# A change to a kernel

A Trainium2 kernel in Tile for eight cores. Each change is traced through the code before it is run; then its result is given, and at the end why.

## The inputs

From the reference program:

~~~python
D_MODEL = 1024
BATCH = 1
SEQ = 2048
DEPTH = 1
HEAD_DIM = 64
N_Q_HEADS = 16
N_KV_HEADS = 4
GROUP = N_Q_HEADS // N_KV_HEADS
ATTN_WIDTH = N_Q_HEADS * HEAD_DIM
KV_WIDTH = N_KV_HEADS * HEAD_DIM
WINDOW = 128
BLOCK = 128
ROT_DIM = HEAD_DIM // 4
ROPE_THETA = 500000.0
NEG_INF = -1e30
LRU_WIDTH = 1024
LRU_BLOCKS = 16
LRU_BLOCK_W = LRU_WIDTH // LRU_BLOCKS
CONV_W = 4
LRU_C = 8.0
MIX_WIDTH = ATTN_WIDTH + LRU_WIDTH
IN_DIM = ATTN_WIDTH + 2 * KV_WIDTH + ATTN_WIDTH + 2 * LRU_WIDTH
SPLITS = tuple(np.cumsum([ATTN_WIDTH, KV_WIDTH, KV_WIDTH, ATTN_WIDTH, LRU_WIDTH]).tolist())
EPS = 1e-6
kernel_name = "hymba_swa_sink_rglru_hybrid"
_drawn_inputs = setup_float32
def setup_float32(seed: int = 0) -> dict:
    key = jax.random.key(0)
    ks = jax.random.split(key, 16)
    f32 = jnp.float32
    x = jax.random.normal(ks[0], (BATCH, SEQ, D_MODEL), f32)
    ln_gain = 1.0 + 0.02 * jax.random.normal(ks[1], (DEPTH, D_MODEL), f32)
    w_in = jax.random.normal(ks[2], (DEPTH, D_MODEL, IN_DIM), f32) * D_MODEL ** -0.5
    sinks = 0.5 * jax.random.normal(ks[3], (DEPTH, N_Q_HEADS), f32)
    conv_w = jax.random.normal(ks[4], (DEPTH, CONV_W, LRU_WIDTH), f32) * CONV_W ** -0.5
    conv_b = 0.02 * jax.random.normal(ks[5], (DEPTH, LRU_WIDTH), f32)
    w_rgate = jax.random.normal(ks[6], (DEPTH, LRU_BLOCKS, LRU_BLOCK_W, LRU_BLOCK_W), f32) * LRU_BLOCK_W ** -0.5
    b_rgate = 0.02 * jax.random.normal(ks[7], (DEPTH, LRU_WIDTH), f32)
    w_igate = jax.random.normal(ks[8], (DEPTH, LRU_BLOCKS, LRU_BLOCK_W, LRU_BLOCK_W), f32) * LRU_BLOCK_W ** -0.5
    b_igate = 0.02 * jax.random.normal(ks[9], (DEPTH, LRU_WIDTH), f32)
    a0 = jax.random.uniform(ks[10], (DEPTH, LRU_WIDTH), f32, 0.9, 0.999)
    sig = a0 ** (1.0 / LRU_C)
    lru_lambda = jnp.log(sig) - jnp.log1p(-sig)
    attn_out_gain = 1.0 + 0.02 * jax.random.normal(ks[11], (DEPTH, ATTN_WIDTH), f32)
    lru_out_gain = 1.0 + 0.02 * jax.random.normal(ks[12], (DEPTH, LRU_WIDTH), f32)
    w_out = jax.random.normal(ks[13], (DEPTH, MIX_WIDTH, D_MODEL), f32) * MIX_WIDTH ** -0.5
    final_gain = 1.0 + 0.02 * jax.random.normal(ks[14], (D_MODEL,), f32)
    return {"x": x, "ln_gain": ln_gain, "w_in": w_in, "sinks": sinks,
            "conv_w": conv_w, "conv_b": conv_b, "w_rgate": w_rgate, "b_rgate": b_rgate,
            "w_igate": w_igate, "b_igate": b_igate, "lru_lambda": lru_lambda,
            "attn_out_gain": attn_out_gain, "lru_out_gain": lru_out_gain,
            "w_out": w_out, "final_gain": final_gain}
def setup_float32(seed=0):
    import zlib
    import numpy as np
    out = dict(_drawn_inputs(seed))
    spreads = {}
    factors = {'sinks': 8.0,
     'b_rgate': 8.0,
     'b_igate': 8.0,
     'attn_out_gain': 5.649,
     'lru_out_gain': 5.897,
     'final_gain': 2.871}
    for name, (base, spread) in spreads.items():
        noise = np.random.default_rng([zlib.crc32(name.encode()), seed]).standard_normal(out[name].shape)
        drawn = base * np.exp(spread * noise) if base else spread * noise
        out[name] = __import__('jax').numpy.asarray(drawn.astype(out[name].dtype))
    for name, factor in factors.items():
        out[name] = (out[name] * factor).astype(out[name].dtype)
    return out
def setup_inputs():
    return {k: jnp.asarray(v).astype(jnp.bfloat16) for k, v in setup_float32(0).items()}
~~~

## The kernel

This version passes the check below.

~~~python
from contextlib import ExitStack
import numpy as np
import ml_dtypes
import concourse.bass as bass
import concourse.tile as tile
from concourse.libnrt import PhysicalAddress, get_dma_mask_from_physical, logical_to_physical_core_id
from concourse import mybir
from concourse.masks import make_identity
BF = mybir.dt.bfloat16
F32 = mybir.dt.float32
U16 = mybir.dt.uint16
U32 = mybir.dt.uint32
ACT = mybir.ActivationFunctionType
ALU = mybir.AluOpType
AX = mybir.AxisListType
PSUM = bass.MemoryType.PSUM
NC8 = 8
D = 1024
S = 2048
T = S // NC8
HALO = 128
W = T + HALO
KC = D // 128
QO, KO, VO, GO, XO, LO = 0, 1024, 1280, 1536, 2560, 3584
EPS = 1e-6
NEG = -1e30
BF_NP = ml_dtypes.bfloat16
def input_shard_spec():
    return {}
def _tables():
    pos = np.arange(S, dtype=np.float64)
    inv = 500000.0 ** (-np.arange(0, 16, 2, dtype=np.float64) / 16)
    ang = pos[None, :] * inv[:, None]
    c, s = np.cos(ang), np.sin(ang)
    C = np.ones((64, HALO + S))
    Sn = np.zeros((64, HALO + S))
    C[0:8, HALO:] = c
    C[8:16, HALO:] = c
    Sn[0:8, HALO:] = -s
    Sn[8:16, HALO:] = s
    C = np.concatenate([C, C], 0)
    Sn = np.concatenate([Sn, Sn], 0)
    P = np.zeros((128, 128))
    for b in (0, 64):
        for d in range(8):
            P[b + 8 + d, b + d] = 1.0
            P[b + d, b + 8 + d] = 1.0
    F = np.zeros((NC8, 128, 18), np.float32)
    for p in range(NC8):
        for r in range(NC8):
            F[p, :, r] = 1.0 if r < p else 0.0
            F[p, :, 8 + r] = 0.0 if (r < p) else 1.0
        F[p, :, 8] = 0.0
        F[p, :, 16] = 0.0 if p == 0 else 1.0
        F[p, :, 17] = NEG if p == 0 else 0.0
    return C.astype(BF_NP), Sn.astype(BF_NP), P.astype(BF_NP), F
def kernel(tc, ins, outs):
    nc = tc.nc
    out = outs[0]
    Cn, Sn, Pn, Fn = _tables()
    tC = nc.inline_tensor(Cn, name="tab_cos")
    tS = nc.inline_tensor(Sn, name="tab_sin")
    tP = nc.inline_tensor(Pn, name="tab_perm")
    tF = nc.inline_tensor(Fn, name="tab_flags")
    V, A, G, PE = nc.vector, nc.scalar, nc.gpsimd, nc.tensor
    win = ins["w_in"][0].rearrange("(k p) n -> p k n", p=128)
    wout = ins["w_out"][0].rearrange("(k p) n -> p k n", p=128)
    x = ins["x"][0]
    groups = [list(range(NC8))]
    with (
        tc.tile_pool(name="const", bufs=1) as cp,
        tc.tile_pool(name="work", bufs=1) as wp,
        tc.tile_pool(name="rot", bufs=2) as rp,
        tc.tile_pool(name="pmm", bufs=3, space=PSUM) as pmm,
        tc.tile_pool(name="ptp", bufs=1, space=PSUM) as ptp,
        ExitStack() as stk,
        tc.manual_schedule(engines={mybir.EngineType.PE, mybir.EngineType.Activation, mybir.EngineType.DVE,
                                    mybir.EngineType.Pool, mybir.EngineType.SP}),
    ):
        pxp = stk.enter_context(tc.tile_pool(name="pxp", bufs=4, space=PSUM))
        grow = cp.tile([8, 128], BF, name="grow")
        nc.sync.dma_start(out=grow[:], in_=ins["ln_gain"][0].rearrange("(c p) -> c p", p=128))
        pid = nc.sync.partition_id()
        xs = [cp.tile([128, D], BF, name=f"xs{t}") for t in range(3)]
        pida = nc.scalar.partition_id()
        nc.scalar.dma_start(out=xs[1][:], in_=x[bass.ds(pida * T, 128), :])
        nc.sync.dma_start(out=xs[2][:], in_=x[bass.ds(pid * T + 128, 128), :])
        nc.sync.dma_start(out=xs[0][:], in_=x[bass.ds((pid * T + (S - HALO)) % S, 128), :])
        NV = 64
        vrow = cp.tile([NV, 128], BF, name="vrow")
        off = {}
        o = 0
        rows = {}
        vrow2 = cp.tile([16, 128], BF, name="vrow2")
        for n, c in [("conv_b", 8), ("b_rgate", 8), ("b_igate", 8), ("lru_lambda", 8)]:
            off[n] = o
            o += c
        off["conv_w"] = o
        def row(eng, n):
            eng.dma_start(out=vrow[off[n]:off[n] + 8, :], in_=ins[n][0].rearrange("(c p) -> c p", p=128))
        warm = cp.tile([128, 512], BF, name="warm")
        V.memset(warm[:], 0.0)
        dummy = cp.tile([128, 2], F32, name="dummy")
        V.memset(dummy[:], 0.0)
        A.activation(dummy[:, 0:1], dummy[:, 1:2], ACT.Softplus)
        row(nc.scalar, "b_rgate")
        nc.scalar.dma_start(out=vrow[o:o + 32, :], in_=ins["conv_w"][0].rearrange("t (c p) -> (t c) p", p=128))
        flags = cp.tile([128, 18], F32, name="flags")
        nc.sync.dma_start(out=flags[:], in_=tF[bass.ds(pid, 1), :, :].rearrange("a p n -> (a p) n"))
        wx = cp.tile([128, KC, D], BF, name="wx")
        wlr = cp.tile([128, KC, D], BF, name="wlr")
        for t, c0, i in [(wx, XO, 0), (wx, XO, 1), (wlr, LO, 0), (wx, XO, 2), (wlr, LO, 1), (wx, XO, 3), (wlr, LO, 2), (wlr, LO, 3)]:
            nc.sync.dma_start(out=t[:, :, i * 256:(i + 1) * 256], in_=win[:, :, c0 + i * 256:c0 + (i + 1) * 256])
        wl = {}
        def load_w(name, c0, cols):
            t = cp.tile([128, KC, cols], BF, name="w_" + name)
            nc.sync.dma_start(out=t[:], in_=win[:, :, c0:c0 + cols])
            wl[name] = t
        cosT = cp.tile([128, W], BF, name="cosT")
        sinT = cp.tile([128, W], BF, name="sinT")
        nc.sync.dma_start(out=cosT[:], in_=tC[:, bass.ds(pid * T, W)])
        nc.sync.dma_start(out=sinT[:], in_=tS[:, bass.ds(pid * T, W)])
        load_w("kv", KO, 512)
        load_w("q0", QO, 512)
        for i in range(2):
            load_w(f"g{i}", GO + i * 512, 512)
        load_w("q1", QO + 512, 512)
        wo = cp.tile([128, 16, D], BF, name="wo")
        for i in range(4):
            j = (i + 2) % 4
            nc.sync.dma_start(out=wo[:, 4 * j:4 * j + 4, :], in_=wout[:, 4 * j:4 * j + 4, :])
        ident = cp.tile([128, 128], BF, name="ident")
        make_identity(nc, ident[:])
        wrb = cp.tile([128, KC, 128], BF, name="wrb")
        wib = cp.tile([128, KC, 128], BF, name="wib")
        V.memset(wrb[:], 0.0)
        V.memset(wib[:], 0.0)
        mtmp = cp.tile([128, 128], F32, name="mtmp")
        V.memset(mtmp[:], 1.0)
        mcur = cp.tile([128, 128], BF, name="mcur")
        V.memset(mcur[:], 1.0)
        mhalf = cp.tile([128, 4], F32, name="mhalf")
        V.memset(mhalf[:], -0.5)
        ones = cp.tile([128, 1], BF, name="ones")
        V.memset(ones[:], 1.0)
        row(nc.gpsimd, "lru_lambda")
        row(nc.gpsimd, "b_igate")
        row(nc.gpsimd, "conv_b")
        for t, n in ((wrb, "w_rgate"), (wib, "w_igate")):
            src = ins[n][0].rearrange("(c two) i d -> two i c d", two=2)
            nc.gpsimd.dma_start(out=t[0:64, :, 0:64], in_=src[0])
            nc.gpsimd.dma_start(out=t[64:128, :, 64:128], in_=src[1])
        pw = pxp.tile([128, 512], F32, name="x")
        def warmup(n):
            for i in range(n):
                PE.matmul(pw[:], warm[:, 128:256], warm[:], start=True, stop=True)
        warmup(6)
        def expand(dst, srcvec, n):
            V.tensor_copy(dst[:], srcvec.unsqueeze(2).to_broadcast([128, 8, n]))
        pv = ptp.tile([128, 8], BF, name="tp")
        PE.transpose(pv[:], grow[:], ident[0:8, 0:8])
        warmup(7)
        gln = cp.tile([128, KC, 128], BF, name="gln")
        expand(gln, pv[:], 128)
        hT = cp.tile([128, KC, W], BF, name="hT")
        ss = cp.tile([128, 3], F32, name="ss")
        rr = cp.tile([128, 3], F32, name="rr")
        phs = {}
        def n_sq(t, on_dve=False):
            junk = wp.tile([128, D], BF, name="a" if on_dve else "junk")
            if on_dve:
                V.scalar_tensor_tensor(junk[:], xs[t][:], 1.0, xs[t][:], ALU.mult, ALU.mult, accum_out=ss[:, t:t + 1])
            else:
                A.activation(junk[:], xs[t][:], ACT.Square, accum_out=ss[:, t:t + 1])
        def n_r(t):
            G.tensor_scalar(ss[:, t:t + 1], ss[:, t:t + 1], 1.0 / D, EPS, ALU.mult, ALU.add)
            G.tensor_tensor(rr[:, t:t + 1], ss[:, t:t + 1], mhalf[:, 0:1], ALU.pow)
            if t == 0:
                G.tensor_tensor(rr[:, 0:1], rr[:, 0:1], flags[:, 16:17], ALU.mult)
        def n_h(t):
            h = wp.tile([128, D], BF, name=("sq", "iu", "w2")[t])
            V.tensor_scalar(h[:], xs[t][:], rr[:, t:t + 1], None, ALU.mult)
            ph = pmm.tile([128, KC, 128], BF, name="mm")
            for k in range(KC):
                PE.transpose(ph[:, k, :], h[:, k * 128:(k + 1) * 128], ident[:])
            warmup(1)
            phs[t] = ph
        def n_e(t):
            V.tensor_tensor(hT[:, :, t * 128:(t + 1) * 128], phs[t][:], gln[:], ALU.mult)
        n_sq(1)
        n_sq(2)
        n_sq(0, True)
        n_r(1)
        n_r(2)
        n_r(0)
        n_h(1)
        n_h(2)
        n_e(1)
        n_h(0)
        n_e(2)
        n_e(0)
        nc.gpsimd.dma_start(out=vrow2[0:8, :], in_=ins["lru_out_gain"][0].rearrange("(c p) -> c p", p=128))
        nc.gpsimd.dma_start(out=vrow2[8:16, :], in_=ins["attn_out_gain"][0].rearrange("(c p) -> c p", p=128))
        perm = cp.tile([128, 128], BF, name="perm")
        nc.gpsimd.dma_start(out=perm[:], in_=tP[:, :])
        sinkb = cp.tile([128, 16], BF, name="sinkb")
        nc.gpsimd.dma_start(out=sinkb[:], in_=ins["sinks"][0].partition_broadcast(128))
        fgb = cp.tile([128, D], BF, name="fgb")
        nc.gpsimd.dma_start(out=fgb[:], in_=ins["final_gain"][:].partition_broadcast(128))
        selm = cp.tile([128, 128], U32, name="selm")
        G.affine_select(out=mtmp[:], in_=mtmp[:], compare_op=ALU.is_gt, fill=0.0, base=0,
                        pattern=[[1, 128]], channel_multiplier=-1)
        G.affine_select(out=mcur[:], in_=mcur[:], compare_op=ALU.is_ge, fill=0.0, base=0,
                        pattern=[[1, 128]], channel_multiplier=-1)
        pv = ptp.tile([128, NV], BF, name="tp")
        PE.transpose(pv[:], vrow[:], ident[0:NV, 0:NV])
        vec = cp.tile([128, NV], F32, name="vec")
        A.copy(vec[:], pv[:])
        def vc(name, i):
            return vec[:, off[name] + i: off[name] + i + 1]
        hbr = cp.tile([128, 16], F32, name="hbr")
        sp = cp.tile([128, 8], F32, name="sp")
        A.activation(sp[:], vec[:, off["lru_lambda"]:off["lru_lambda"] + 8], ACT.Softplus, scale=-1.0)
        chn = cp.tile([128, 8], F32, name="chn")
        chp = cp.tile([128, 8], F32, name="chp")
        G.tensor_scalar(hbr[:], vec[:, off["b_rgate"]:off["b_rgate"] + 16], 0.5, None, ALU.mult)
        G.tensor_scalar(chn[:], sp[:], -4.0, None, ALU.mult)
        G.tensor_scalar(chp[:], sp[:], 4.0, None, ALU.mult)
        u = wp.tile([128, KC, T], BF, name="u")
        a = wp.tile([128, KC, T], F32, name="a")
        w2 = wp.tile([128, KC, T], F32, name="w2")
        iu = wp.tile([128, KC, T], BF, name="iu")
        sr = wp.tile([128, KC], F32, name="sr")
        sgl = wp.tile([128, KC, T], BF, name="sgl")
        xp, cv, trs, ys, ats, gls, tis = {}, {}, {}, {}, {}, {}, {}
        def x_part(c, lo, hi):
            for k in range(KC):
                PE.matmul(xp[c][:, lo:hi], wx[:, k, c * 128:c * 128 + 128], hT[:, k, HALO - 3 + lo:HALO - 3 + hi],
                          start=k == 0, stop=k == KC - 1)
        def x_ident(c):
            cv[c] = rp.tile([128, T], F32, name="cv")
            A.activation(cv[c][:], xp[c][:, 0:T], ACT.Identity, bias=vc("conv_b", c), scale=vc("conv_w", c))
        def x_tap(c, tap):
            dst = u[:, c, :] if tap == 3 else cv[c][:]
            V.scalar_tensor_tensor(dst, xp[c][:, tap:tap + T], vc("conv_w", tap * 8 + c), cv[c][:], ALU.mult, ALU.add)
        def gates(c):
            pg = pmm.tile([128, 2, T], F32, name="mm")
            PE.matmul(pg[:, 0, :], wrb[:, c, :], u[:, c, :], start=True, stop=True)
            PE.matmul(pg[:, 1, :], wib[:, c, :], u[:, c, :], start=True, stop=True)
            tr = trs[c] = rp.tile([128, T], F32, name="tr")
            A.activation(tr[:], pg[:, 0, :], ACT.Tanh, bias=hbr[:, c:c + 1], scale=0.5, accum_out=sr[:, c:c + 1])
            ti = rp.tile([128, T], BF, name="ti")
            A.activation(ti[:], pg[:, 1, :], ACT.Tanh, bias=hbr[:, 8 + c:9 + c], scale=0.5)
            if c >= 6:
                tis[c] = ti
            else:
                G.tensor_tensor(iu[:, c, :], ti[:], u[:, c, :], ALU.mult)
                G.tensor_tensor(iu[:, c, :], iu[:, c, :], u[:, c, :], ALU.add)
        def log_a(c):
            if c % 2 == 0:
                ys[c // 2] = rp.tile([128, 2, T], F32, name="y")
            V.tensor_scalar(ys[c // 2][:, c % 2, :], trs[c][:], 1.0, chn[:, c:c + 1], ALU.add, ALU.mult)
        def decay(P):
            y = ys[P]
            c2 = slice(2 * P, 2 * P + 2)
            A.activation(a[:, c2, :], y[:], ACT.Exp)
            th = rp.tile([128, 2, T], F32, name="th")
            A.activation(th[:], y[:], ACT.Tanh, scale=-1.0)
            a2 = rp.tile([128, 2, T], F32, name="a2")
            (V if P == 3 else G).tensor_tensor(a2[:], a[:, c2, :], a[:, c2, :], ALU.mult)
            ats[P] = (a2, th)
        def one_m(P):
            a2, th = ats[P]
            V.scalar_tensor_tensor(w2[:, 2 * P:2 * P + 2, :], a2[:], 1.0, th[:], ALU.add, ALU.mult)
        def g_lru(c):
            if c % 2 == 0:
                gls[c // 2] = pmm.tile([128, 2, T], F32, name="mm")
            for k in range(KC):
                PE.matmul(gls[c // 2][:, c % 2, :], wlr[:, k, c * 128:c * 128 + 128], hT[:, k, HALO:W],
                          start=k == 0, stop=k == KC - 1)
            if c % 2:
                A.copy(sgl[:, c - 1:c + 1, :], gls[c // 2][:])
        carry = wp.tile([128, 2, KC], F32, name="carry")
        tot = wp.tile([128, KC], F32, name="tot")
        for c in range(KC + 2):
            if 0 <= c - 2 < KC:
                log_a(c - 2)
                if c - 2 in tis:
                    V.scalar_tensor_tensor(iu[:, c - 2, :], tis[c - 2][:], 1.0, u[:, c - 2, :], ALU.add, ALU.mult)
            if c >= 4 and c % 2 == 0:
                one_m((c - 4) // 2)
            if c < KC:
                if c == 0:
                    for j in (0, 1):
                        xp[j] = pxp.tile([128, 512], F32, name="x")
                        x_part(j, 3, 131)
                    for j in (0, 1):
                        x_part(j, 131, 259)
                    for j in (0, 1):
                        x_part(j, 0, 3)
                elif c > 1:
                    xp[c] = pxp.tile([128, 512], F32, name="x")
                    x_part(c, 0, T + 3)
                x_ident(c)
                for tap in (1, 2, 3):
                    x_tap(c, tap)
            if c == KC + 1:
                V.scalar_tensor_tensor(tot[:], sr[:], float(T), chn[:], ALU.add, ALU.mult)
            if c >= 3 and c % 2:
                decay((c - 3) // 2)
            if 1 <= c <= KC:
                g_lru(c - 1)
                gates(c - 1)
        A.activation(carry[:, 0, :], tot[:], ACT.Exp)
        qT = cp.tile([128, 8, T], BF, name="w_qT")
        qs = {}
        def q_mm(c2):
            pm = pmm.tile([128, 2, T], F32, name="mm")
            for j in range(2):
                c = c2 * 2 + j
                for k in range(KC):
                    PE.matmul(pm[:, j, :], wl[f"q{c // 4}"][:, k, (c % 4) * 128:(c % 4) * 128 + 128], hT[:, k, HALO:W],
                              start=k == 0, stop=k == KC - 1)
            qr = rp.tile([128, 2, T], BF, name="y")
            A.copy(qr[:], pm[:])
            qs[c2] = qr
        def q_rope(c2, now=True):
            qr = qs[c2]
            if c2 < 2:
                pp = pxp.tile([128, 512], F32, name="x")
            else:
                pp = pmm.tile([128, 512], F32, name="mm")
            PE.matmul(pp[:], perm[:], qr[:].rearrange("p j t -> p (j t)"), start=True, stop=True)
            cb = cosT[:, HALO:W].unsqueeze(1).to_broadcast([128, 2, T])
            sb = sinT[:, HALO:W].unsqueeze(1).to_broadcast([128, 2, T])
            t1 = rp.tile([128, 2, T], BF, name="th")
            G.tensor_tensor(t1[:], qr[:], cb, ALU.mult)
            def rest():
                t2 = rp.tile([128, 2, T], BF, name="a2")
                V.tensor_tensor(t2[:], pp[:].rearrange("p (j t) -> p j t", j=2), sb, ALU.mult)
                V.tensor_tensor(qT[:, c2 * 2: c2 * 2 + 2, :], t1[:], t2[:], ALU.add)
            if now:
                rest()
            qs[c2] = rest
        kT = wp.tile([128, 4, W], BF, name="kT")
        for g2 in range(2):
            pm = pxp.tile([128, 512], F32, name="x")
            for k in range(KC):
                PE.matmul(pm[:, 0:W], wl["kv"][:, k, g2 * 128:(g2 + 1) * 128], hT[:, k, :], start=k == 0, stop=k == KC - 1)
            kr = wp.tile([128, W], BF, name=f"kr{g2}")
            V.tensor_copy(kr[:], pm[:, 0:W])
            ys[g2] = kr
        one_m(3)
        uu = wp.tile([128, KC, T], BF, name="sq")
        for hf in range(2):
            s4 = slice(hf * 4, hf * 4 + 4)
            A.activation(uu[:, s4], w2[:, s4], ACT.Sqrt, scale=0.25)
        vv = wp.tile([128, 3, 4, 65], BF, name="vv")
        G.memset(vv[:, :, :, 64:65], 1.0)
        vps = []
        for t in range(3):
            pm = pxp.tile([128, 512], F32, name="x")
            vps.append(pm)
            for k in range(KC):
                PE.matmul(pm[:, 0:256], hT[:, k, t * 128:(t + 1) * 128], wl["kv"][:, k, 256:512],
                          start=k == 0, stop=k == KC - 1)
        pv2 = ptp.tile([128, 16], BF, name="tp")
        PE.transpose(pv2[:], vrow2[:], ident[0:16, 0:16])
        vec2 = cp.tile([128, 16], F32, name="vec2")
        A.copy(vec2[:], pv2[:])
        gag = cp.tile([128, KC, 128], BF, name="gln")
        for hf in range(2):
            A.activation(sgl[:, hf * 4:hf * 4 + 4, :], sgl[:, hf * 4:hf * 4 + 4, :], ACT.Silu)
        for t in range(3):
            A.copy(vv[:, t, :, 0:64], vps[t][:, 0:256].rearrange("p (g d) -> p g d", g=4))
        for hf in range(2):
            s4 = slice(hf * 4, hf * 4 + 4)
            V.tensor_tensor(uu[:, s4], uu[:, s4], iu[:, s4], ALU.mult)
            for c in range(hf * 4, hf * 4 + 4):
                hl = rp.tile([128, T], F32, name="cv")
                V.tensor_tensor_scan(hl[:], a[:, c, :], uu[:, c, :], 0.0, ALU.mult, ALU.add)
                if c:
                    V.tensor_copy(carry[:, 1, c - 1:c], hp[:, T - 1:T])
                hp = hl
        V.tensor_copy(carry[:, 1, 7:8], hp[:, T - 1:T])
        allc = wp.tile([128, NC8, 2, KC], F32, name="allc")
        with tc.collective(replica_groups=groups, shared_outs=[allc[:]], sems=1) as cc:
            inc = cc.remote_dma_broadcast_einops(allc[:], carry[:], remote_sem=cc.sems[0],
                                                 repeat="R p a c -> S p R a c")
            cc.wait_inc(cc.sems[0], inc, acquire=[allc[:]])
        q_mm(0)
        q_mm(1)
        def k_rope(t):
            kr = ys[t][:, 0:W]
            pp = pxp.tile([128, 512], F32, name="x")
            PE.matmul(pp[:, 0:W], perm[:], kr, start=True, stop=True)
            t1 = rp.tile([128, 512], BF, name="th")[:, 0:W]
            V.tensor_tensor(t1, kr, cosT[:], ALU.mult)
            t2 = rp.tile([128, 512], BF, name="a2")[:, 0:W]
            V.tensor_tensor(t2, pp[:, 0:W], sinT[:], ALU.mult)
            for e in range(2):
                r = slice(e * 64, e * 64 + 64)
                V.tensor_tensor(kT[r, t * 2 + e, :], t1[r, :], t2[r, :], ALU.add)
                nc.sync.dma_start(out=kT[64 - e * 64:128 - e * 64, t * 2 + e, :], in_=kT[r, t * 2 + e, :])
        vd = wp.tile([128, 2, 4, 65], BF, name="vd")
        nsink = cp.tile([128, 16], F32, name="nsink")
        sga = cp.tile([128, 2, D], BF, name="w_sga")
        def g_attn(n, b):
            pm = pmm.tile([128, 512], F32, name="mm")
            for k in range(KC):
                PE.matmul(pm[:], hT[:, k, HALO + b * 128:HALO + (b + 1) * 128], wl[f"g{n}"][:, k, :],
                          start=k == 0, stop=k == KC - 1)
            A.activation(sga[:, b, n * 512:(n + 1) * 512], pm[:], ACT.Silu)
            for c in (8 + 4 * n + 2 * b, 9 + 4 * n + 2 * b):
                if c % 2:
                    A.activation(wo[:, c, :], wo[:, c, :], ACT.Copy, scale=vec2[:, c - 8:c - 7])
        k_rope(0)
        g_attn(0, 0)
        k_rope(1)
        V.tensor_tensor(vd[:], vv[:, 1:3], vv[:, 0:2], ALU.subtract)
        g_attn(0, 1)
        q_rope(0)
        V.tensor_scalar(nsink[:], sinkb[:], -1.0, None, ALU.mult)
        V.tensor_copy(selm[:], mtmp[:])
        g_attn(1, 0)
        q_rope(1, False)
        expand(gag, vec2[:, 8:16], 128)
        for c in (8, 10, 12, 14):
            G.tensor_scalar(wo[:, c, :], wo[:, c, :], vec2[:, c - 8:c - 7], None, ALU.mult)
        g_attn(1, 1)
        qs[1]()
        stk.close()
        pss = stk.enter_context(tc.tile_pool(name="pss", bufs=2, space=PSUM))
        ca = wp.tile([128, KC, NC8], F32, name="ca")
        ch = wp.tile([128, KC, NC8], F32, name="ch")
        m1 = flags[:, 0:8].unsqueeze(1).to_broadcast([128, KC, NC8])
        m2 = flags[:, 8:16].unsqueeze(1).to_broadcast([128, KC, NC8])
        hs = wp.tile([128, KC, NC8], F32, name="hs")
        yl = wp.tile([128, KC, T], BF, name="w2")
        ysq = wp.tile([128, KC, T], BF, name="iu")
        def carry_in():
            V.tensor_tensor(ca[:], allc[:, :, 0, :].rearrange("p r c -> p c r"), m1, ALU.mult)
            V.tensor_tensor(ch[:], allc[:, :, 1, :].rearrange("p r c -> p c r"), m1, ALU.mult)
            V.tensor_tensor(ca[:], ca[:], m2, ALU.add)
            V.memset(ca[:, :, 0:1], 0.0)
            V.tensor_tensor_scan(hs[:].rearrange("p c r -> p (c r)"), ca[:].rearrange("p c r -> p (c r)"),
                                 ch[:].rearrange("p c r -> p (c r)"), 0.0, ALU.mult, ALU.add)
            for c in range(KC):
                V.tensor_tensor_scan(yl[:, c, :], a[:, c, :], uu[:, c, :], hs[:, c, NC8 - 1:NC8], ALU.mult, ALU.add)
        def lru_gate(b):
            ts = slice(b * 128, (b + 1) * 128)
            V.tensor_tensor(yl[:, :, ts], yl[:, :, ts], sgl[:, :, ts], ALU.mult)
            A.activation(ysq[:, :, ts], yl[:, :, ts], ACT.Square)
        selb = selm[:].unsqueeze(1).to_broadcast([128, 4, 128])
        mcb = mcur[:].unsqueeze(1).to_broadcast([128, 4, 128])
        ya = wp.tile([128, 2, D], BF, name="sq")
        yaT = wp.tile([128, 2, 8, 128], BF, name="sgl")
        sa = wp.tile([128, 4], F32, name="sa")
        un = {}
        def att_a(i):
            b, g = divmod(i, 4)
            st = pss.tile([128, 4, 256], F32, name="s")
            for s in range(4):
                r = slice((s // 2) * 64, (s // 2) * 64 + 64)
                PE.matmul(st[:, s, :], qT[r, g * 2 + s % 2, b * 128:(b + 1) * 128],
                          kT[r, g, b * 128:b * 128 + 256], start=True, stop=True)
            if b == 0:
                A.activation(st[:, :, 0:128], st[:, :, 0:128], ACT.Identity, bias=flags[:, 17:18], scale=1.0)
            V.copy_predicated(st[:, :, 128:256], selb, st[:, :, 0:128])
            un[i] = st
        def att_max(i):
            nm = rp.tile([128, 4], F32, name="nm")
            V.tensor_reduce(nm[:], un[i][:, :, 128:256], axis=AX.X, op=ALU.max, negate=True)
            un[i] = (un[i], nm)
        def att_exp(i):
            b, g = divmod(i, 4)
            st, nm = un[i]
            nm2 = nm[:].rearrange("p (e j) -> p e j", e=2)
            V.scalar_tensor_tensor(nm2, nm2, 0.125, nsink[:, g * 4:g * 4 + 4].rearrange("p (j e) -> p e j", e=2), ALU.mult, ALU.min)
            es = rp.tile([128, 4], F32, name="es")
            G.tensor_tensor(es[:].rearrange("p (e j) -> p e j", e=2), nm2, sinkb[:, g * 4:g * 4 + 4].rearrange("p (j e) -> p e j", e=2), ALU.add)
            pr = rp.tile([128, 4, 128], BF, name="pr")
            for s in range(4):
                A.activation(pr[:, s, :], st[:, s, 128:256], ACT.Exp, bias=nm[:, s:s + 1], scale=0.125)
            A.activation(es[:], es[:], ACT.Exp)
            un[i] = (pr, es)
        def att_c(i):
            pr, es = un[i]
            pT = ptp.tile([128, 4, 128], BF, name="tp")
            for s in range(4):
                PE.transpose(pT[:, s, :], pr[:, s, :], ident[:])
            pa = rp.tile([128, 4, 128], BF, name="pa")
            pc = rp.tile([128, 4, 128], BF, name="pc")
            A.copy(pa[:], pT[:])
            un[i] = (pa, pc, es)
        def att_pc(i):
            pa, pc, es = un[i]
            V.tensor_tensor(pc[:], pa[:], mcb, ALU.mult)
        def att_d(i):
            b, g = divmod(i, 4)
            pa, pc, es = un[i]
            po = pmm.tile([128, 4, 65], F32, name="mm")
            for s in range(4):
                PE.matmul(po[:, s, :], pa[:, s, :], vv[:, b, g, :], start=True, stop=False)
                PE.matmul(po[:, s, :], pc[:, s, :], vd[:, b, g, :], start=False, stop=True)
            un[i] = (po, es)
        def att_e1(i):
            po, es = un[i]
            ri = rp.tile([128, 4], F32, name="ri")
            V.tensor_tensor(ri[:], po[:, :, 64], es[:], ALU.add)
            un[i] = (po, ri)
        def att_e2(i):
            b, g = divmod(i, 4)
            po, ri = un[i]
            V.reciprocal(ri[:], ri[:])
            gs = rp.tile([128, 4, 64], BF, name="gs")
            V.tensor_tensor(gs[:], po[:, :, 0:64], ri[:].unsqueeze(2).to_broadcast([128, 4, 64]), ALU.mult)
            hv = lambda ap: ap[:, b, g * 256:(g + 1) * 256].rearrange("p (j e d) -> p e j d", e=2, d=64)
            V.tensor_tensor(hv(ya), gs[:].rearrange("p (e j) d -> p e j d", e=2), hv(sga), ALU.mult)
        acc = wp.tile([128, 2, D], F32, name="a")
        fin = cp.tile([128, 2, D], BF, name="w_g1")
        every = [cp.tile([128, NC8, D], BF, name="wx"), cp.tile([128, NC8, D], BF, name="wlr")]
        fs = wp.tile([128, 6], F32, name="fs")
        sl = wp.tile([128, 2], F32, name="sl")
        def rstd(dst, src):
            G.tensor_scalar(dst, src, 1.0 / D, EPS, ALU.mult, ALU.add)
            G.tensor_tensor(dst, dst, mhalf[:, 0:1], ALU.pow)
        def lru_stat(b):
            ps = ptp.tile([128, 4], F32, name="tp")
            for c in range(KC):
                PE.matmul(ps[:, 0:1], ysq[:, c, b * 128:(b + 1) * 128], ones[:], start=c == 0, stop=c == KC - 1)
            V.tensor_copy(sl[:, b:b + 1], ps[:, 0:1])
            rstd(sl[:, b:b + 1], sl[:, b:b + 1])
        def lru_out(b, c0, cn):
            cs = slice(c0, c0 + cn)
            pm = pmm.tile([128, 512], F32, name="mm")
            for c in range(KC):
                PE.matmul(pm[:, 0:cn], yl[:, c, b * 128:(b + 1) * 128], wo[:, 8 + c, cs], start=c == 0, stop=c == KC - 1)
            def fin_acc():
                A.activation(acc[:, b, cs], pm[:, 0:cn], ACT.Copy, scale=sl[:, b:b + 1])
                G.tensor_tensor(acc[:, b, cs], acc[:, b, cs], xs[1 + b][:, cs], ALU.add)
            return fin_acc
        def ya_t(i):
            b, g = divmod(i, 4)
            pt2 = pmm.tile([128, 2, 128], BF, name="mm")
            for j in range(2):
                c = 2 * g + j
                PE.transpose(pt2[:, j, :], ya[:, b, c * 128:(c + 1) * 128], ident[:])
            V.tensor_tensor(yaT[:, b, 2 * g:2 * g + 2, :], pt2[:], gag[:, 2 * g:2 * g + 2, :], ALU.mult)
        def ya_stat(b):
            junk = wp.tile([128, D], BF, name="junk")
            A.activation(junk[:], ya[:, b, :], ACT.Square, accum_out=sa[:, b:b + 1])
            rstd(sa[:, b:b + 1], sa[:, b:b + 1])
        def att_out(b, c0, cn, i, part=None):
            cs = slice(c0, c0 + cn)
            pm = pmm.tile([128, 512], F32, name="mm")
            def mm(lo, hi):
                for c in range(lo, hi):
                    PE.matmul(pm[:, 0:cn], yaT[:, b, c, :], wo[:, c, cs], start=c == 0, stop=c == KC - 1)
            mm(0, KC if part is None else part)
            def fin_acc():
                if part is not None:
                    mm(part, KC)
                V.scalar_tensor_tensor(acc[:, b, cs], pm[:, 0:cn], sa[:, b:b + 1], acc[:, b, cs], ALU.mult, ALU.add)
                junk = wp.tile([128, D], BF, name="junk")
                A.activation(junk[:, 0:cn], acc[:, b, cs], ACT.Square, accum_out=fs[:, 3 * b + i:3 * b + i + 1])
            return fin_acc
        def scale_out(b, c0, cn):
            cs = slice(c0, c0 + cn)
            V.scalar_tensor_tensor(fin[:, b, cs], acc[:, b, cs], fs[:, 3 * b:3 * b + 1], fgb[:, cs], ALU.mult, ALU.mult)
        def send(cc, waves):
            for arm in tc.SwitchCoreId([mybir.EngineType.Pool], n=256):
                nid = arm.node_id_4 & 1
                me = arm.logical % 8
                first = arm.logical - me
                ph = [logical_to_physical_core_id(first + r, nid, trn_type="TRN2") for r in range(8)]
                masks = [get_dma_mask_from_physical(ph[r], ph[0]) for r in range(8)]
                pa = PhysicalAddress.from_phys(ph[0])
                if not me and waves[0][3] == 0:
                    cc.wait_entry_barrier(synchronizes=[e[:] for e in every])
                for b, c0, cn, slot in waves:
                    if me:
                        cc.remote_dma(every[b][:, me, c0:c0 + cn], fin[:, b, c0:c0 + cn], remote_sem=cc.sems[slot],
                                      pid=pa.pnc, routing_id=pa.rid, dma_engine_mask=masks[me])
                    else:
                        inc = sum(bin(masks[r]).count("1") for r in range(1, 8))
                        cc.wait_inc(cc.sems[slot], inc, acquire=[every[b][:, 1:8, c0:c0 + cn]])
        def store(waves):
            for b, c0, cn, _ in waves:
                nc.sync.dma_start(out=out[0][b * 128:(b + 1) * 128, c0:c0 + cn], in_=fin[:, b, c0:c0 + cn])
            with tc.If(pid == 0):
                for b, c0, cn, _ in waves:
                    nc.sync.dma_start(out=out[0].rearrange("(r t p) f -> t p r f", r=NC8, t=2, p=128)[b][:, 1:8, c0:c0 + cn],
                                      in_=every[b][:, 1:8, c0:c0 + cn])
        def step(i, F, G2=None):
            f = None
            att_c(i - 1)
            if i < 7:
                att_a(i + 1)
            if F:
                f = F()
            att_pc(i - 1)
            if i < 7:
                att_max(i + 1)
                att_exp(i + 1)
            if f:
                f()
            att_d(i - 1)
            att_e1(i - 1)
            if G2:
                G2()
            att_e2(i - 1)
            if i >= 2:
                ya_t(i - 2)
        w0 = [(0, 0, 1024, 0)]
        w1 = [(1, 0, 512, 1), (1, 512, 512, 2)]
        carry_in()
        att_a(0)
        q_mm(2)
        att_max(0)
        att_exp(0)
        lru_gate(0)
        att_a(1)
        q_rope(2)
        q_mm(3)
        att_max(1)
        att_exp(1)
        lru_gate(1)
        att_c(0)
        q_rope(3)
        att_a(2)
        f = lru_out(0, 0, 512)
        att_pc(0)
        att_max(2)
        att_exp(2)
        att_d(0)
        att_e1(0)
        att_e2(0)
        lru_stat(0)
        lru_stat(1)
        f()
        step(2, lambda: lru_out(0, 512, 512))
        step(3, lambda: lru_out(1, 0, 512))
        with tc.collective(replica_groups=groups, shared_outs=[every[0][:], every[1][:]], sems=3) as cc:
            step(4, lambda: lru_out(1, 512, 256))
            ya_t(3)
            ya_stat(0)
            f0 = att_out(0, 0, 512, 0)
            att_c(4)
            att_a(6)
            f1 = att_out(0, 512, 512, 1)
            att_pc(4)
            att_max(6)
            f0()
            att_exp(6)
            att_d(4)
            att_e1(4)
            f1()
            att_e2(4)
            V.tensor_tensor(fs[:, 0:1], fs[:, 0:1], fs[:, 1:2], ALU.add)
            rstd(fs[:, 0:1], fs[:, 0:1])
            att_c(5)
            att_a(7)
            f = lru_out(1, 768, 256)
            att_pc(5)
            scale_out(0, 0, 512)
            att_max(7)
            att_exp(7)
            scale_out(0, 512, 512)
            att_d(5)
            f()
            att_e1(5)
            att_e2(5)
            ya_t(4)
            send(cc, w0)
            store(w0)
            att_c(6)
            att_pc(6)
            ya_t(5)
            att_d(6)
            att_e1(6)
            att_e2(6)
            att_c(7)
            att_pc(7)
            ya_t(6)
            att_d(7)
            att_e1(7)
            att_e2(7)
            ya_stat(1)
            f0 = att_out(1, 0, 512, 0, 6)
            f1 = att_out(1, 512, 256, 1, 6)
            ya_t(7)
            f0()
            f1()
            V.tensor_tensor(fs[:, 3:4], fs[:, 3:4], fs[:, 4:5], ALU.add)
            G.tensor_scalar(fs[:, 3:4], fs[:, 3:4], 1.0 / D, EPS, ALU.mult, ALU.add)
            att_out(1, 768, 256, 2)()
            V.scalar_tensor_tensor(fs[:, 3:4], fs[:, 5:6], 1.0 / D, fs[:, 3:4], ALU.mult, ALU.add)
            G.tensor_tensor(fs[:, 3:4], fs[:, 3:4], mhalf[:, 0:1], ALU.pow)
            scale_out(1, 0, 512)
            scale_out(1, 512, 512)
            send(cc, w1)
            store(w1)
~~~

## The check

Each version is built for the chip and then run in the instruction-level simulator with its race detector on. The run must end, and the outputs must be finite and agree with the reference within bounds. A version can fail by a data race, a semaphore race, a deadlock, NaN or inf, wrong values, a read of memory that it has not written, or a refusal by the build. The simulator fills memory that was never written with NaN and refuses most reads of bytes that still belong to an earlier tile. Tile gives a tile its slot at its first write; tiles of one tag take their slots in the order in which the code first writes them, while other ready work may be reordered; a deadlock over slots is found when the kernel is built.

## Change 1, to the kernel above

~~~diff
--- before.py
+++ after.py
@@ -71,6 +71,7 @@
         tc.tile_pool(name="const", bufs=1) as cp,
         tc.tile_pool(name="work", bufs=1) as wp,
         tc.tile_pool(name="rot", bufs=2) as rp,
+        tc.tile_pool(name="rots", bufs=4) as rsm,
         tc.tile_pool(name="pmm", bufs=3, space=PSUM) as pmm,
         tc.tile_pool(name="ptp", bufs=1, space=PSUM) as ptp,
         ExitStack() as stk,
@@ -110,11 +111,13 @@
         wx = cp.tile([128, KC, D], BF, name="wx")
         wlr = cp.tile([128, KC, D], BF, name="wlr")
         for t, c0, i in [(wx, XO, 0), (wx, XO, 1), (wlr, LO, 0), (wx, XO, 2), (wlr, LO, 1), (wx, XO, 3), (wlr, LO, 2), (wlr, LO, 3)]:
-            nc.sync.dma_start(out=t[:, :, i * 256:(i + 1) * 256], in_=win[:, :, c0 + i * 256:c0 + (i + 1) * 256])
+            for k in range(0, KC, 4):
+                nc.sync.dma_start(out=t[:, k:k + 4, i * 256:(i + 1) * 256], in_=win[:, k:k + 4, c0 + i * 256:c0 + (i + 1) * 256])
         wl = {}
         def load_w(name, c0, cols):
             t = cp.tile([128, KC, cols], BF, name="w_" + name)
-            nc.sync.dma_start(out=t[:], in_=win[:, :, c0:c0 + cols])
+            for k in range(0, KC, 2):
+                nc.sync.dma_start(out=t[:, k:k + 2, :], in_=win[:, k:k + 2, c0:c0 + cols])
             wl[name] = t
         cosT = cp.tile([128, W], BF, name="cosT")
         sinT = cp.tile([128, W], BF, name="sinT")
@@ -126,9 +129,9 @@
             load_w(f"g{i}", GO + i * 512, 512)
         load_w("q1", QO + 512, 512)
         wo = cp.tile([128, 16, D], BF, name="wo")
-        for i in range(4):
-            j = (i + 2) % 4
-            nc.sync.dma_start(out=wo[:, 4 * j:4 * j + 4, :], in_=wout[:, 4 * j:4 * j + 4, :])
+        for i in range(16):
+            j = (i + 8) % 16
+            nc.sync.dma_start(out=wo[:, j:j + 1, :], in_=wout[:, j:j + 1, :])
         ident = cp.tile([128, 128], BF, name="ident")
         make_identity(nc, ident[:])
         wrb = cp.tile([128, KC, 128], BF, name="wrb")
@@ -411,9 +414,6 @@
                 PE.matmul(pm[:], hT[:, k, HALO + b * 128:HALO + (b + 1) * 128], wl[f"g{n}"][:, k, :],
                           start=k == 0, stop=k == KC - 1)
             A.activation(sga[:, b, n * 512:(n + 1) * 512], pm[:], ACT.Silu)
-            for c in (8 + 4 * n + 2 * b, 9 + 4 * n + 2 * b):
-                if c % 2:
-                    A.activation(wo[:, c, :], wo[:, c, :], ACT.Copy, scale=vec2[:, c - 8:c - 7])
         k_rope(0)
         g_attn(0, 0)
         k_rope(1)
@@ -425,10 +425,10 @@
         g_attn(1, 0)
         q_rope(1, False)
         expand(gag, vec2[:, 8:16], 128)
-        for c in (8, 10, 12, 14):
-            G.tensor_scalar(wo[:, c, :], wo[:, c, :], vec2[:, c - 8:c - 7], None, ALU.mult)
+        for c in range(8, 16):
+            V.tensor_scalar(wo[:, c, :], wo[:, c, :], vec2[:, c - 8:c - 7], None, ALU.mult)
         g_attn(1, 1)
-        qs[1]()
+        A.activation(dummy[:, 0:1], dummy[:, 1:2], ACT.Exp)
         stk.close()
         pss = stk.enter_context(tc.tile_pool(name="pss", bufs=2, space=PSUM))
         ca = wp.tile([128, KC, NC8], F32, name="ca")
@@ -469,7 +469,7 @@
             V.copy_predicated(st[:, :, 128:256], selb, st[:, :, 0:128])
             un[i] = st
         def att_max(i):
-            nm = rp.tile([128, 4], F32, name="nm")
+            nm = rsm.tile([128, 4], F32, name="nm")
             V.tensor_reduce(nm[:], un[i][:, :, 128:256], axis=AX.X, op=ALU.max, negate=True)
             un[i] = (un[i], nm)
         def att_exp(i):
@@ -477,8 +477,8 @@
             st, nm = un[i]
             nm2 = nm[:].rearrange("p (e j) -> p e j", e=2)
             V.scalar_tensor_tensor(nm2, nm2, 0.125, nsink[:, g * 4:g * 4 + 4].rearrange("p (j e) -> p e j", e=2), ALU.mult, ALU.min)
-            es = rp.tile([128, 4], F32, name="es")
-            G.tensor_tensor(es[:].rearrange("p (e j) -> p e j", e=2), nm2, sinkb[:, g * 4:g * 4 + 4].rearrange("p (j e) -> p e j", e=2), ALU.add)
+            es = rsm.tile([128, 4], F32, name="es")
+            V.tensor_tensor(es[:].rearrange("p (e j) -> p e j", e=2), nm2, sinkb[:, g * 4:g * 4 + 4].rearrange("p (j e) -> p e j", e=2), ALU.add)
             pr = rp.tile([128, 4, 128], BF, name="pr")
             for s in range(4):
                 A.activation(pr[:, s, :], st[:, s, 128:256], ACT.Exp, bias=nm[:, s:s + 1], scale=0.125)
@@ -506,7 +506,7 @@
             un[i] = (po, es)
         def att_e1(i):
             po, es = un[i]
-            ri = rp.tile([128, 4], F32, name="ri")
+            ri = rsm.tile([128, 4], F32, name="ri")
             V.tensor_tensor(ri[:], po[:, :, 64], es[:], ALU.add)
             un[i] = (po, ri)
         def att_e2(i):
@@ -615,6 +615,7 @@
         w0 = [(0, 0, 1024, 0)]
         w1 = [(1, 0, 512, 1), (1, 512, 512, 2)]
         carry_in()
+        qs[1]()
         att_a(0)
         q_mm(2)
         att_max(0)
~~~

### Trace

1. The diff, hunk by hunk.
 - New SBUF pool `rots` (`rsm`, bufs=4), opened between `rot` and `pmm`.
 - `wx`/`wlr` loads: each of the 8 pieces becomes two DMAs, k in {0, 4}.
 - `load_w`: one DMA becomes four, k in {0, 2, 4, 6}.
 - `wo` load: 4 DMAs become 16, j = 8..15 then 0..7.
 - `g_attn`: the ScalarE scaling of the odd `wo` rows is removed.
 - GpSimd scaling of rows 8, 10, 12, 14 becomes VectorE scaling of rows 8..15; `qs[1]()` leaves its place before `stk.close()`; a dummy `Exp` on ScalarE replaces it.
 - Tags `nm`, `es`, `ri` move from `rp` to `rsm`; the `es` add moves from GpSimd to VectorE.
 - `qs[1]()` now stands after `carry_in()` and before `att_a(0)`.

2. Pool `rots`. Each tile is `[128, 4]` F32, 16 bytes a partition, padded to 32. Three tags of four slots take 384 bytes; 192 leave `rot`. Growth is 192 bytes. PSUM is unchanged: `pmm` 3 banks, `ptp` 1, `pxp` 4, which makes 8.

3. `wx`/`wlr` loads. First trip i=0: k=0 writes `t[:, 0:4, 0:256]`, k=4 writes `t[:, 4:8, 0:256]`. The last trip, i=3, ends at column 1024. Source and destination are both `[128, 4, 256]`. Every byte that `x_part` and `g_lru` read is written once. The halves are disjoint, so unordered completion across DMA engines does no harm.

4. `load_w`. k=0, 2, 4, 6 cover rows 0..7 of `KC = 8`. The pieces are disjoint and the tile in `wl[name]` is the same one. `fin` takes tag `w_g1` later; its first write is `scale_out(0, ...)`, after the last read of `wl["g1"]` in `g_attn(1, 1)`, and the tile dependencies cover all four writers.

5. `wo`. i=0 gives j=8, i=7 gives 15, i=8 gives 0, i=15 gives 7: sixteen rows, each once. `wo[:, j:j+1, :]` and `wout[:, j:j+1, :]` are both `[128, 1, 1024]`. A 128-partition tile uses all 16 engines, far below the descriptor limit of the Trainium skill's page "DMA: Bandwidth & Descriptors".

6. `wo` scaling. Before: odd rows 9, 11, 13, 15 on ScalarE and even rows on GpSimd. After: `for c in range(8, 16): V.tensor_scalar(...)`, each row once, scalar `vec2[:, c - 8:c - 7]`, columns 0..7, which hold `lru_out_gain`. Was a row scaled twice or missed? The old ScalarE loop is gone entirely and the new range holds all eight, so no. `vec2` is written by `A.copy(vec2[:], pv2[:])` before. The F32 `[128, 1]` scalar and the in-place BF row are legal in SBUF for VectorE. The first reader is `lru_out(0, 0, 512)`, later in the code.

7. Dummy `Exp`. It reads `dummy[:, 1:2]`, memset to 0, and writes `dummy[:, 0:1]`, which nothing reads. exp(0) = 1 is finite. Its ScalarE neighbours are the `Silu` of `g_attn(1, 1)` and later work, with no shared operand. It only brings a table load forward.

8. Tags `nm`, `es`, `ri`. `att_max(0)` takes slot 0, `att_max(1)` slot 1, `att_max(4)` slot 0 again. The last reader of `nm` 0 is the fourth `Exp` of `att_exp(0)`, well before. `att_exp(7)` is the eighth `es`, slot 3, after `es` 3 has been read by `att_e1(3)`. More slots only relax waits.

9. `es` on VectorE. Inputs are `nm2` (F32, SBUF) and `sinkb` (BF, SBUF), both starting at partition 0, so the different-quadrant hazard does not arise. `nm2` was written by the preceding VectorE instruction; the Trainium skill's VectorE page warns that a same-engine read after write needs more than program order, and the wait for it is generated from the recorded dependency. `A.activation(es[:], es[:], ACT.Exp)` follows on the other engine as before.

10. The moved `qs[1]()`: SBUF side. `rest` reads `t1` (tag `th`) and first writes `t2` (tag `a2`). `th` order: k_rope 0, k_rope 1, q_rope 0, q_rope 1, q_rope 2. The q_rope 2 tile needs the slot of q_rope 0, whose reader ran earlier. `a2` order: q_rope 0, `qs[1]`, q_rope 2; `qs[1]()` precedes `q_rope(2)` in the code. No cycle of slots forms.

11. The moved `qs[1]()`: consumers. It writes `qT[:, 2:4, :]`. `att_a(0)` has g=0 and reads `qT` rows 0 and 1, written by `q_rope(0)`. `att_a(1)` reads rows 2 and 3 and comes after `qs[1]()`. Every read follows its write in the code.

12. The moved `qs[1]()`: PSUM side. `rest` reads `pp`, a tile of `pxp` because c2=1 is below 2. The new order is `stk.close()`, `pss` opened, `carry_in()`, `qs[1]()`, `att_a(0)`. So `pp` is read after its pool has closed. Can a `pss` tile overwrite it? `pss` needs 2 slots of 4 x 256 x 4 = 4096 bytes, 2 banks each: 4 banks, and only the four of `pxp` are free. The `pxp` tiles are `pw`, eight `xp`, two for kr, three `vps`, two k_rope, two q_rope: 18. `pp` is index 17; under plain rotation 17 mod 4 = 1, a bank of the first `st`.

13. Is there an order between the VectorE read of `pp` and the TensorE matmuls of `att_a(0)`? No data links them: those matmuls read `qT` rows 0 and 1 and `kT`. On VectorE the read sits behind `carry_in()`, which waits on the collective's `allc`, so without a generated wait TensorE would be far ahead. All then rests on the release of `pp`. Releases are generated after tracing, one per tile, depending on all accessors, and the late read is an accessor. `pss` tiles receive slots only at their first write, `att_a(0)`, which the code places after `qs[1]()`. With the release counting that read, the matmul waits for it, and VectorE reaches it without needing `att_a(0)`: `carry_in()` needs `allc`, `flags`, `a` and `uu`, all from code before `att_a(0)`. So there is neither race nor cycle.

14. What is not printed: whether closing a pool freezes the release at that moment or forbids a later use of the tile. A frozen release would give a race on PSUM between TensorE and VectorE; a prohibition would be a build refusal. The Trainium skill does not say.

15. Weighing. DMA splits, scaling, slots and the engine move all close. The only serious access is the read of `pp` after `stk.close()`. It is closed by the per-tile release over all accessors and by `qs[1]()` standing before `att_a(0)`, the first write of `pss`. The forecast is a narrow pass, with a PSUM race on that read as the chief alternative.

Verdict before the run: it passes the check (chance of passing: 52 in 100).

### Result

The version passed the check.

## Why change 1 passed

A near version deadlocked:

~~~text
concourse.bass_interp.DeadlockException: Deadlock detected!
Tile tp_1065 (needed by I-1066, InstMatmult from kernel.py::530) is waiting for a slot of tag 'tp' (without tag= or offset=, a tile's tag is its name) of pool 'ptp' (bufs=1); all of that tag's slots are held by tp_1053.
Tile es_1030 (needed by I-1031, InstTensorTensor from kernel.py::480) is waiting for a slot of tag 'es' (without tag= or offset=, a tile's tag is its name) of pool 'rot' (bufs=2); all of that tag's slots are held by es_939, es_985.
If the tiles on a line above must be live at the same time, raise bufs= for their tag or give some of them another tag.
[cut]
~~~

From that version to this one:

~~~diff
--- before.py
+++ after.py
@@ -72,4 +72,5 @@
         tc.tile_pool(name="work", bufs=1) as wp,
         tc.tile_pool(name="rot", bufs=2) as rp,
+        tc.tile_pool(name="rots", bufs=4) as rsm,
         tc.tile_pool(name="pmm", bufs=3, space=PSUM) as pmm,
         tc.tile_pool(name="ptp", bufs=1, space=PSUM) as ptp,
@@ -469,5 +470,5 @@
             un[i] = st
         def att_max(i):
-            nm = rp.tile([128, 4], F32, name="nm")
+            nm = rsm.tile([128, 4], F32, name="nm")
             V.tensor_reduce(nm[:], un[i][:, :, 128:256], axis=AX.X, op=ALU.max, negate=True)
             un[i] = (un[i], nm)
@@ -477,5 +478,5 @@
             nm2 = nm[:].rearrange("p (e j) -> p e j", e=2)
             V.scalar_tensor_tensor(nm2, nm2, 0.125, nsink[:, g * 4:g * 4 + 4].rearrange("p (j e) -> p e j", e=2), ALU.mult, ALU.min)
-            es = rp.tile([128, 4], F32, name="es")
+            es = rsm.tile([128, 4], F32, name="es")
             V.tensor_tensor(es[:].rearrange("p (e j) -> p e j", e=2), nm2, sinkb[:, g * 4:g * 4 + 4].rearrange("p (j e) -> p e j", e=2), ALU.add)
             pr = rp.tile([128, 4, 128], BF, name="pr")
@@ -506,5 +507,5 @@
         def att_e1(i):
             po, es = un[i]
-            ri = rp.tile([128, 4], F32, name="ri")
+            ri = rsm.tile([128, 4], F32, name="ri")
             V.tensor_tensor(ri[:], po[:, :, 64], es[:], ALU.add)
             un[i] = (po, ri)
~~~

The place most easily broken is the `es` add, which this change moves from GpSimd to VectorE. In the main sequence `att_exp(2)` comes before `att_e1(0)`, and each `step(i)` issues `att_exp(i + 1)` before `att_e1(i - 1)`. So three `es` tiles must be live: `att_e1` has read neither `es` 0 nor `es` 1 when `es` 2 is first written.

The rule is in the message and the code: a first write waits for a slot, and VectorE is in `manual_schedule`, so it keeps the written order. With two slots, `V.tensor_tensor(es...)` for `es` 2 waits for `att_e1(0)`, which stands behind it on the same queue. The near run says so: `es_1030` waits, slots held by `es_939` and `es_985`. The other line follows: `tp_1053` is `lru_stat(0)`'s tile, freed by a VectorE `tensor_copy` behind the stall, so `tp_1065` waits too (likely; twelve ids apart, as eight matmuls, one copy, two GpSimd instructions and the next tile give).

`es = rsm.tile(...)` from `bufs=4` covers three. In the original kernel GpSimd did the wait, leaving VectorE free to reach `att_e1(0)`.

On a chip. No chip run of this version is shown, and a pass in the simulator leaves that open.

The trace in hindsight. The forecast was right. Step 13 decided it, through `pp`, but the near run broke elsewhere. Step 8 tested the slots at four deep and never counted how many `es` tiles are live; step 9 checked operands of the moved add, not its place before `att_e1` on VectorE.

Step 15 is false in "The only serious access is the read of `pp`": the first write of `es` 2 is another, needing three slots.

The doubt of step 14, a left-out builder rule, is settled for this build and the simulator: the read of `pp` after `stk.close()` was neither refused nor reported as a race.

To carry over. When a tile's first write moves onto the in-order engine that also does the read freeing an older tile of its tag, count the tiles live at that write against `bufs=`.
